# A change to a kernel

A Trainium2 kernel in raw Bass. Each change is traced through the code before it is run; then its result is given, and at the end why.

## The inputs

From the reference program:

~~~python
D_MODEL = 1024
BATCH = 1
SEQ = 512
DEPTH = 1
GRID_W = 64
CTX_LEN = 256
MIX_WIDTH = D_MODEL
RWKV_WIDTH = MIX_WIDTH // 2
HEAD_SIZE = 64
RWKV_HEADS = RWKV_WIDTH // HEAD_SIZE
FNET_WIDTH = MIX_WIDTH - RWKV_WIDTH
FNET_GROUPS = 8
FNET_GROUP_W = FNET_WIDTH // FNET_GROUPS
DECAY_LORA = 64
ICLR_LORA = 64
GATE_LORA = 128
N_DIR = 2
SHIFT_WIDTH = 3 * RWKV_WIDTH + N_DIR * (DECAY_LORA + ICLR_LORA + GATE_LORA)
IN_WIDTH = SHIFT_WIDTH + FNET_WIDTH
N_EXPERTS = 32
TOP_K = 4
D_FF = D_MODEL
SWIGLU_LIMIT = 7.0
SWIGLU_ALPHA = 1.702
EXPERT_BLOCK = 128
DEEPNORM_ALPHA = (2.0 * DEPTH) ** 0.25
DEEPNORM_BETA = (8.0 * DEPTH) ** -0.25
LN_EPS = 1e-5
GN_EPS = 64e-5
DEPTH_2 = 2
HEAD_DIM = 64
Q_BLOCK = 128
ROPE_THETA = 10000.0
EPS = 1e-6
NSA_HEADS = 8
NSA_KV_GROUPS = 2
NSA_CMP_LEN = 32
NSA_CMP_STRIDE = 16
NSA_CMP_HIDDEN = 128
NSA_SEL_LEN = 64
NSA_SEL_TOPK = 16
NSA_WINDOW = 512
FORCE_SCORE = 1e9
NSA_WIDTH = NSA_HEADS * HEAD_DIM
NSA_KV_WIDTH = NSA_KV_GROUPS * HEAD_DIM
def setup_inputs(seed=0):
    out = dict(first_inputs(seed))
    for name, value in second_inputs(seed + 1).items():
        if name != "x":
            out[name + "_2"] = value
    return out
def setup_inputs(seed=0):
    import zlib
    import numpy as np
    out = dict(_drawn_inputs(seed))
    spreads = {}
    factors = {'c_ctx': 2.88,
     'b_ada': 3.591,
     'w2_decay': 8.0,
     'a0': 3.39,
     'a2_iclr': 3.948,
     'r_k': 7.457,
     'k_k': 5.135,
     'k_a': 5.708,
     'gn_g': 8.0,
     'gn_b': 8.0,
     'b_fno': 8.0,
     'b_router': 8.0,
     'b1': 8.0,
     'b2': 8.0,
     'norm_g_2': 3.075,
     'mem_norm_g_2': 8.0,
     'nsa_q_norm_2': 8.0,
     'nsa_k_norm_2': 8.0,
     'cmp_pe_k_2': 8.0,
     'cmp_pe_v_2': 4.24,
     'fox_q_norm_2': 8.0,
     'fox_k_norm_2': 8.0,
     'mem_q_norm_2': 8.0,
     'mem_k_norm_2': 8.0}
    for name, (base, spread) in spreads.items():
        noise = np.random.default_rng([zlib.crc32(name.encode()), seed]).standard_normal(out[name].shape)
        drawn = base * np.exp(spread * noise) if base else spread * noise
        out[name] = __import__('jax').numpy.asarray(drawn.astype(out[name].dtype))
    for name, factor in factors.items():
        out[name] = (out[name] * factor).astype(out[name].dtype)
    return out
~~~

## The kernel

This version passes the check below. Parts that the changes do not touch are left out, as marked.

~~~python
from contextlib import ExitStack, contextmanager
import numpy as np
import concourse.bass as bass
from concourse import mybir
F32 = mybir.dt.float32
F32R = mybir.dt.float32r
I32 = mybir.dt.int32
U32 = mybir.dt.uint32
ALU = mybir.AluOpType
ACT = mybir.ActivationFunctionType
AX_X = mybir.AxisListType.X
P = 128
D = 1024
KD = D // P
SEQ = 512
# ... lines 16 to 22 left out
HS = 64
SHIFT = 2048
FN = 512
E = 32
TOPK = 4
CH = 64
# ... lines 29 to 34 left out
LIMIT = 7.0
SW_ALPHA = 1.702
# ... lines 37 to 45 left out
RING = 20
LATE_SLOTS = 4
EARLY = 9
RING_AT = 229344 - RING * 8192
# ... lines 50 to 109 left out
        at, where, parts = 0, {}, []
# ... lines 111 to 127 left out
def stage(nc, *names):
    keep = ExitStack()
    sems = [keep.enter_context(nc.semaphore(f"{n}_{LEFT['turn']}")) for n in names]
    for s in LEFT["sems"]:
        nc.gpsimd.sem_clear(s)
    with nc.Block() as block:
        yield (block, *sems)
    LEFT["keep"].close()
    LEFT["keep"], LEFT["sems"], LEFT["turn"] = keep, sems, 1 - LEFT["turn"]
# ... lines 137 to 144 left out
    shape = list(ap.shape)
    shape[axis] = n
# ... lines 147 to 175 left out
def front(nc, A, ps, T, Q, ring, first_weights, H, spill):
    S = T["s"]
    nq = 4
    ada_names = [f"ada_in{i}" for i in range(len(ring))]
    with stage(nc, *ada_names, "lat_in", "ctx_in", "tab_in", "col_in", "ln_in", "c_in", "w_first", "sig_ready", "wide_ready", "prod", "part_out",
               "cols", "mapped", "sel_ready", "var_ready", "root_ready", "scaled", "turned", "turned_out", "normed", "spilled", "hi_done", "lo_done",
               "dve_step", "pool_step") as sems:
        block, ada_in = sems[0], sems[1:1 + len(ring)]
# ... lines 184 to 216 left out
        def _(act):
# ... lines 218 to 245 left out
            for v, k in jobs:
                act.activation(result(v, k, "hi"), rows_at(v, k), ACT.Identity, bias=Q["map"][:, k, v:v + 1],
                               scale=Q["map"][:, KD + k, v:v + 1]).then_inc(hi_done, 1)
# ... lines 249 to 285 left out
                dve.tensor_tensor(x[:, t, :], x[:, t, :], Q["bias"][:, :], ALU.add).then_inc(normed, 1)
# ... lines 287 to 300 left out
                dve.tensor_tensor(result(v, k, "lo"), h, result(v, k, "hi").bitcast(F32), ALU.subtract).then_inc(lo_done, 1)
# ... lines 302 to 356 left out
def project_in(nc, A, bank, T, H, ring, whi, wlo, F, rows_out, cleared):
# ... lines 358 to 360 left out
    with stage(nc, *names, "mu_in", "mu_ready", "lat", "ctx", "padded", "kept", "dve_step", "padded_used", "shift_done", "squashed", "w_hi", "w_lo",
               "wf_zeroed", "tab_in", "par_in", "mix_in") as sems:
        block, w_in = sems[0], sems[1:1 + nb]
        mu_in, mu_ready, lat, ctx, padded, kept, dve_step, padded_used, shift_done, squashed, w_hi, w_lo, wf_zeroed, tab_in, par_in, mix_in = sems[1 + nb:]
# ... lines 365 to 398 left out
        def _(pe):
            for j in range(tiles):
# ... lines 401 to 403 left out
                high, low = whi[j % 2], wlo[j // 2 % nb][:, :, (j % 2) * P:(j % 2) * P + P]
# ... lines 405 to 414 left out
        def _(act):
# ... lines 416 to 422 left out
            for j in range(tiles):
# ... lines 424 to 448 left out
                act.activation(T["mT"][:, j, SEQ:ALLT], bank[2 * (j % 2) + 1][:, 0:CTX], ACT.Copy,
                               scale=T["mu"][:, 1, j:j + 1]).then_inc(kept, 1)
# ... lines 451 to 492 left out
    for part in range(2):
# ... lines 494 to 496 left out
        mm = pe.matmul(ps[:, bank, m * 256:(m + 1) * 256], rows[:, k, m * P:(m + 1) * P], weights[:, k, :, :].rearrange("p s d -> p (s d)"),
                       start=(k == 0), stop=(k == KD - 1))
    return mm
def keep_head(sp, kvrows, made, l, c, kept):
    for part in range(2):
        sp.dma_start(kvrows[l, part].rearrange("(m p) (h d) -> p m h d", p=P, h=4)[:, :, c, :], made[:, :, part * P:(part + 1) * P]).then_inc(kept, 16)
def rwkv_prepare(nc, A, ps, T, W, c, memt, kvrows, kv1_in):
    S = T["s"]
# ... lines 505 to 508 left out
    with stage(nc, "low", "sig", "sq_in", "sumsq", "capped", "root", "inverse", "spread", "exp_in", "exps", "rk_ready", "rk_sum",
# ... lines 510 to 528 left out
        def _(pe):
            cut = slice(c * P, (c + 1) * P)
            def lower(d, i):
                lo, hi = HS * d, HS * d + HS
# ... lines 533 to 616 left out
        def _(dve):
            done = Chain(dve, dve_step)
            done(dve.tensor_scalar(W["kk"][:, :], k, par[:, 6:7], None, ALU.mult))
# ... lines 620 to 642 left out
                dve.scalar_tensor_tensor(out=W["arow"][:, d, 0:2 * TT, 1, :], in0=chunked[0], scalar=par[:, 4 + d:5 + d],
                                         in1=chunked[1], op0=ALU.mult, op1=ALU.mult).then_inc(rk_ready, 1)
            dve.wait_ge(spread, 1)
            done(dve.tensor_tensor(W["kk"][:, :], W["kk"][:, :], wide(1), ALU.mult))
            for d in range(2):
# ... lines 648 to 652 left out
                for c2 in range(2):
                    mine, place = slice(CH * c2, CH * c2 + CH), slice(CH * (1 - c2), CH * (1 - c2) + CH)
                    last = dve.scalar_tensor_tensor(out=ar[:, :, 0, place], in0=tiles(W["kk"][:, :])[:, :, mine], scalar=-1.0,
                                                    in1=tiles(W["e1"][:, d, :])[:, :, mine], op0=ALU.mult, op1=ALU.mult)
# ... lines 657 to 667 left out
        to = T["mT"][:, c + 4 * i, 0:256 * n].rearrange("p (k n) -> p k n", k=n)
# ... lines 669 to 674 left out
def rwkv_chunks(nc, A, ps, T, W, c, memt, kv0_in):
    S = T["s"]
# ... lines 677 to 683 left out
    halves = [slice(0, HS), slice(HS, P)]
# ... lines 685 to 698 left out
    with stage(nc, "eyes", "scores", "masked", "seeded", "turned", "moved", "y_begun", "x_begun", "akv", "akv_out",
# ... lines 700 to 702 left out
        y_prod, y_out, x_prod, x_out, t_prod, t_out = (by_group[i * nq:(i + 1) * nq] for i in range(6))
# ... lines 704 to 890 left out
        def _(dve):
# ... lines 892 to 916 left out
            def tail(g):
# ... lines 918 to 926 left out
                for c2 in range(2):
                    mine = slice(4 * g + c2, 4 * g + 4, 2)
# ... lines 929 to 944 left out
        at = (4 + 2 * c + q) * 512
        for half in range(2):
            sp.dma_start(W["ada"][2 * q + half], w[:, 4 * half:4 * half + 4, at:at + 512]).then_inc(ada_in, 16)
    at = (4 + 2 * c) * 512
    sp.dma_start(W["adab"][:, :], A["b_ada"][:, at:at + 1024]).then_inc(ada_in, 16)
def rwkv_close(nc, A, ps, T, W, c, memt, kvrows, kv0_in, kv1_in, ada_in, mods, mods_kept):
    S = T["s"]
    order = [[LATCH + i for i in range(NCH - LATCH)] + list(range(LATCH)),
             [NCH - 1 - i for i in range(NCH - LATCH)] + [LATCH - 1 - i for i in range(LATCH)]]
    halves = [slice(0, HS), slice(HS, P)]
    GATES, SEEN, HEADS, MODS, SUMS, TURNED = 2, 4, 6, 0, 2, 7
    with stage(nc, "zeroed", "moved0", "moved1", "state0", "state1", "seen", "based", "gates", "gate_kept", "shaped", "var_in", "root", "rw", "turned",
# ... lines 957 to 1001 left out
                pool.tensor_tensor(W["part"][0:1, q, :], W["part"][0:1, q, :], W["adab"][:, q * 512:(q + 1) * 512], ALU.add).then_inc(part_full, 1)
# ... lines 1003 to 1055 left out
        def _(act):
# ... lines 1057 to 1068 left out
            for q in range(2):
                act.wait_ge(ada_sum, q + 1)
                act.activation(W["modrow"][:, q * 512:(q + 1) * 512], ps[0:1, SUMS + q, :], ACT.Copy, bias=1.0 if c == 2 else 0.0).then_inc(mod_row, 1)
            act.wait_ge(turned, 1)
            act.activation(T["mixT"][:, c, :], ps[:, TURNED, :], ACT.Copy).then_inc(mixed, 1)
            act.wait_ge(mixed, 1)
        @block.vector
        def _(dve):
# ... lines 1077 to 1085 left out
            for h in range(2):
                mine = W["yr"][:, :, :, h * HS:(h + 1) * HS].rearrange("p t d s -> p (t d) s")
# ... lines 1088 to 1102 left out
def fourier(nc, A, ps, T, B, Y, memt):
    F = T["b"]
    halves = SEQ // 2
    with stage(nc, "folded", "folded_out", "chan", "chan_out", "pos", "pos_out", "mem_in", "mg_in", "mt", "mt_out", "mean_in", "root", "memt_kept",
# ... lines 1107 to 1118 left out
        def _(dve):
# ... lines 1120 to 1129 left out
            dve.tensor_scalar(T["memrs"][:, :], T["memrs"][:, :], 1.0 / D, RMS_EPS, ALU.mult, ALU.add).then_inc(mean_in, 1)
# ... lines 1131 to 1179 left out
        def _(act):
# ... lines 1181 to 1188 left out
            for j in range(4):
                act.wait_ge(pos, j + 1)
                act.activation(B["spec"][:, j, 0:halves], ps[:, 4 + j, 0:halves], ACT.Identity, bias=B["bf"][:, j:j + 1]).then_inc(pos_out, 1)
def mix_out(nc, A, ps, T, spill, H, K, N, kvrows, mods, mods_kept):
    S = T["s"]
    with stage(nc, "w_in0", "w_in1", "w_in2", "w_in3", "x_in", "gate_in", "mod_in", "row_hi", "row_lo", "hi_done", "lo_done", "prod", "dve_step", "pool_step",
               "kv_in", "kv_mean", "kv_root") as sems:
        block, w_in, (x_in, gate_in, mod_in, row_hi, row_lo, hi_done, lo_done, prod, dve_step, pool_step, kv_in, kv_mean, kv_root) = sems[0], sems[1:5], sems[5:]
# ... lines 1197 to 1200 left out
        def _(sp):
            for q in range(4):
                n, part = q // 2, q % 2
                sp.dma_start(K["raw"][q][:, :, :], w[:, 4 * part:4 * part + 4, n * 512:(n + 1) * 512]).then_inc(w_in[q], 16)
# ... lines 1205 to 1208 left out
            sp.dma_start(N["g1"][:, :], mods[0, 0:D].partition_broadcast(P)).then_inc(gate_in, 16)
            sp.dma_start(x[:, :, :], spill[:, 0:4096].rearrange("p (t d) -> p t d", t=TT)).then_inc(x_in, 16)
            sp.dma_start(N["gain"][:, :], A["ln1_g"].partition_broadcast(P)).then_inc(mod_in, 16)
            sp.dma_start(N["bias"][:, :], A["ln1_b"].partition_broadcast(P)).then_inc(mod_in, 16)
            sp.dma_start(N["shift"][:, :], mods[0, D:2 * D].partition_broadcast(P)).then_inc(mod_in, 16)
            sp.dma_start(N["scale"][:, :], mods[0, 2 * D:3 * D].partition_broadcast(P)).then_inc(mod_in, 16)
# ... lines 1215 to 1220 left out
            done(pool.tensor_tensor(N["scale"][:, :], N["scale"][:, :], N["gain"][:, :], ALU.mult))
        @block.tensor
        def _(pe):
            pe.wait_ge(row_lo, 4)
            for q in range(4):
                n, part = q // 2, q % 2
                pe.wait_ge(lo_done, q + 1)
                for m in range(TT):
                    o, at = ps[:, 4 * n + m, :], slice(m * P, (m + 1) * P)
                    for k in range(4):
                        kk = 4 * part + k
# ... lines 1232 to 1238 left out
        def _(act):
            for j in range(4):
                act.activation(H["hi"][:, 2 * j:2 * j + 2, :], T["mixT"][:, 2 * j:2 * j + 2, :], ACT.Copy).then_inc(row_hi, 1)
            for q in range(4):
                act.wait_ge(w_in[q], 16)
                act.activation(K["hi"][q][:, :, :], K["raw"][q][:, :, :], ACT.Copy).then_inc(hi_done, 1)
# ... lines 1245 to 1247 left out
        def _(dve):
            done = Chain(dve, dve_step)
            for j in range(4):
                at = slice(2 * j, 2 * j + 2)
                dve.wait_ge(row_hi, j + 1)
                dve.tensor_tensor(H["lo"][:, at, :], T["mixT"][:, at, :], H["hi"][:, at, :].bitcast(F32), ALU.subtract).then_inc(row_lo, 1)
            for q in range(4):
                dve.wait_ge(hi_done, q + 1)
                dve.tensor_tensor(K["lo"][q][:, :, :], K["raw"][q][:, :, :], K["hi"][q][:, :, :].bitcast(F32), ALU.subtract).then_inc(lo_done, 1)
# ... lines 1257 to 1269 left out
            for n in range(2):
                cut = slice(n * 512, (n + 1) * 512)
                for m in range(TT):
                    dve.wait_ge(prod, TT * n + m + 1)
                    done(dve.tensor_tensor(N["gated"][:, m % 2, :], ps[:, 4 * n + m, :], N["g1"][:, cut], ALU.mult))
                    done(dve.scalar_tensor_tensor(out=x[:, m, cut], in0=x[:, m, cut], scalar=ALPHA, in1=N["gated"][:, m % 2, :], op0=ALU.mult, op1=ALU.add))
                    done(dve.bn_stats(six[:, m, n, :], x[:, m, cut]))
def settle(nc, A, ps, T, R, M, N, spill, rows_in, raw_in, stored, kmt):
    S = T["s"]
    JK = TT * TOPK
# ... lines 1280 to 1298 stand in the diff
                sp.wait_ge(kept, t + 1)
                sp.dma_start(spill[:, t * D:(t + 1) * D], x[:, t, :]).then_inc(saved, 16)
            sp.wait_ge(saved, 16 * TT)
        @block.gpsimd
        def _(pool):
            done = Chain(pool, pool_step)
            done(pool.memset(M["none"][:, :], 0))
            done(pool.memset(M["yrow"][:, :], 0.0))
            pool.wait_ge(h_ready, TT)
            for t in range(TT):
# ... lines 1309 to 1318 stand in the diff
                pe.wait_ge(h_ready, t + 1)
                if t >= 2:
                    pe.wait_ge(ht_out, t - 1)
                for k in range(KD):
                    mm = pe.transpose(ps[:, 2 * (t % 2) + k // 4, (k % 4) * P:(k % 4) * P + P], h[:, t, k * P:(k + 1) * P], S("ident"))
                mm.then_inc(turned, 1)
            def logits(t):
                pe.wait_ge(ht_out, t + 1)
                o = ps[:, 4, t * E:(t + 1) * E]
# ... lines 1328 to 1353 left out
            for tt in range(TT):
                last = pe.matmul(ps[:, 5, P:P + E], S("ones"), R["sel"][:, tt, :], start=(tt == 0), stop=(tt == TT - 1))
            last.then_inc(rank, 1)
            pe.wait_ge(gated, 1)
            for tt in range(TT):
                last = pe.transpose(ps[0:E, 6, tt * P:(tt + 1) * P], R["gates"][:, tt, :], S("ident"))
            last.then_inc(gt_turned, 1)
            pe.wait_ge(listed, 1)
            for j in range(JK):
                for lanes in (slice(0, 64), slice(64, P)):
# ... lines 1364 to 1366 left out
        def _(act):
            act.wait_ge(var_ready, 1)
            act.activation(mv[:, :, 1], mv[:, :, 1], ACT.Sqrt).then_inc(root_ready, 1)
# ... lines 1370 to 1372 left out
            act.wait_ge(scaled, 1)
            for t in range(TT):
                act.activation(x[:, t, :], x[:, t, :], ACT.Identity, scale=mv[:, t, 1:2], bias=N["minus"][:, t:t + 1]).then_inc(normed, 1)
            for t in range(TT):
                act.wait_ge(turned, t + 1)
                act.activation(N["hT"][:, :, t * P:(t + 1) * P], ps[:, 2 * (t % 2):2 * (t % 2) + 2, :].rearrange("p b (k s) -> p (b k) s", s=P),
                               ACT.Copy).then_inc(ht_out, 1)
                act.dma_start(rows_in[t * P:(t + 1) * P, :], h[:, t, :]).then_inc(stored, 16)
# ... lines 1381 to 1388 stand in the diff
            act.activation(T["g4"][:, :, :], T["g4"][:, :, :], ACT.Exp).then_inc(e4, 1)
            act.wait_ge(gt_turned, 1)
            act.activation(T["gT"][:, :], ps[0:E, 6, :], ACT.Copy).then_inc(gt_out, 1)
            act.wait_ge(gt_out, 1)
            act.wait_ge(kt_saved, 16 * LAYERS)
        @block.vector
        def _(dve):
# ... lines 1396 to 1398 left out
            dve.tensor_scalar(mv[:, :, 1], mv[:, :, 1], LN_EPS, None, ALU.add).then_inc(var_ready, 1)
            dve.wait_ge(root_ready, 1)
            done(dve.reciprocal(mv[:, :, 1], mv[:, :, 1]))
            dve.scalar_tensor_tensor(out=N["minus"][:, :], in0=mv[:, :, 0], scalar=-1.0, in1=mv[:, :, 1], op0=ALU.mult, op1=ALU.mult).then_inc(scaled, 1)
            for t in range(TT):
                dve.wait_ge(normed, t + 1)
                dve.tensor_tensor(h[:, t, :], x[:, t, :], N["scale"][:, :], ALU.mult).then_inc(taken, 1)
                dve.wait_ge(taken, t + 1)
                dve.tensor_tensor(h[:, t, :], h[:, t, :], N["shift"][:, :], ALU.add).then_inc(h_ready, 1)
# ... lines 1408 to 1412 left out
            dve.tensor_tensor(T["g4"][:, :, :], R["m8"][:, :, 0:TOPK], bc(R["m8"][:, :, 0], 2, TOPK), ALU.subtract).then_inc(top, 1)
# ... lines 1414 to 1430 left out
            done(dve.tensor_tensor(R["part"][:, :, :], R["eq"][:, :, :], bc(g4, 2, E), ALU.mult))
# ... lines 1432 to 1453 left out
                done(dve.tensor_reduce(dst, R["part"][:, :, :], AX_X, ALU.add))
# ... lines 1455 to 1457 left out
            done(dve.tensor_copy(T["slot"][:, :], R["row"][:, :]))
# ... lines 1459 to 1467 left out
            done(dve.tensor_tensor(pairs, place, bc(S("iota")[:, 0:E], 1, E), ALU.mult))
# ... lines 1469 to 1471 left out
            done(dve.tensor_scalar(R["list"][:, :], ps[:, 7, 0:MAXB], 2.0, S("halves")[:, 64:65], ALU.mult, ALU.add))
def piece_source(A, e, s):
    w1 = A["w1"][0, e].rearrange("(k p) n -> p k n", p=P)
    w2 = A["w2"][0, e].rearrange("(k p) n -> p k n", p=P)
    if s < 8:
        return w1[:, 2 * (s % 4):2 * (s % 4) + 2, (s // 4) * D:(s // 4 + 1) * D]
    return w2[:, 2 * (s - 8):2 * (s - 8) + 2, :]
def experts(nc, A, ps, T, R, M, raw_in, stored, cleared, gathered, rows_in, rows_out):
    S = T["s"]
    NP, NS, EU = 12, RING, RING // int(np.gcd(RING, 12))
    HT = 64
# ... lines 1483 to 1491 stand in the diff
            return r, lambda top=MAXB - 1: eng.snap(r, min_val=first, max_val=top)
        def blocks_of(eng, e):
            return eng.value_load(R["nblki"][0:1, bass.ds(e, 1)], min_val=1, max_val=SEQ // HT)
        def expert_at(eng, e):
            return eng.value_load(R["order"][0:1, bass.ds(e, 1)], min_val=0, max_val=E - 1)
        @block.sync
        def _(sp):
            r, now = counter(sp, "sp_blocks")
            def reload(e, j, count):
                sp.reg_add(r, r, blocks_of(sp, e))
                w = now(MAXB)
                for s in range(count):
                    slot, ahead = (NP * j + s) % NS, NS + s
                    if s == 0 or ahead % NP == 0:
                        source = expert_at(sp, e + ahead // NP)
                    sp.wait_ge(used, w * NP + s + 1)
                    sp.dma_start(M["raw"][:, (slot + LATE_SLOTS) % RING, :, :], piece_source(A, source, ahead % NP)).then_inc(raw_in[slot], 16)
            sp.wait_ge(gathered, 16)
            for g in range(EARLY, NS):
                if g == NP:
                    source = expert_at(sp, 1)
                sp.dma_start(M["raw"][:, (g + LATE_SLOTS) % RING, :, :], piece_source(A, 0 if g < NP else source, g % NP)).then_inc(raw_in[g], 16)
            whole = (E * NP - NS) // NP // EU
            with sp.Fori(0, whole) as i:
                for j in range(EU):
                    reload(i * EU + j, j, NP)
            for e in range(whole * EU, E):
                left = E * NP - NS - NP * e
                if left > 0:
                    reload(e, e % EU, min(NP, left))
        @block.gpsimd
        def _(pool):
            r, now = counter(pool, "pool_blocks")
            def gather(w):
                pool.wait_ge(stored, 16 * TT)
                pool.wait_ge(indexed, w + 1)
# ... lines 1528 to 1565 stand in the diff
                    w = now()
                    def piece(s):
                        slot, turn_no = (NP * j + s) % NS, (NP * j + s) // NS
                        pe.wait_ge(raw_in[slot], i * (16 * EU * NP // NS) + (16 * turn_no + 16))
                        for k in range(2):
                            kk = 2 * (s % 4) + k
                            for h in range(2):
                                part = slice(HT * h, HT * h + HT)
                                if s < 8:
# ... lines 1575 to 1581 stand in the diff
                        for i2 in range(2):
                            o, x = ps[:, ROWS_T, (2 * p + i2) * P:(2 * p + i2 + 1) * P], M["arow"][:, p, i2 * P:(i2 + 1) * P]
                            if p:
                                mm = pe.transpose(o, x, S("ident"))
                                continue
                            for part in (slice(0, HT), slice(HT, P)):
                                mm = pe.matmul(o[part, :], x[:, part], S("ident"), start=True, stop=True)
                        mm.then_inc(at, 1)
                    pe.wait_ge(x_out, w + 1)
# ... lines 1591 to 1596 left out
                    piece(6)
                    turn_act(0)
                    piece(7)
                    pe.wait_ge(y_out, w + 1)
                    pe.wait_ge(at_out, 2 * w + 1)
                    piece(8)
# ... lines 1603 to 1622 stand in the diff
            def write(at_row):
                for h in range(2):
                    act.dma_start(rows_out[bass.ds(at_row, HT), h * 512:(h + 1) * 512], M["yrow"][HT * h:HT * h + HT, :]).then_inc(written, 16)
            def rows_turned(w):
                act.wait_ge(turned, w + 2)
                act.activation(M["xT"][:, :, :].rearrange("p (b k) s -> p k b s", b=2), ps[:, TURNED, :].rearrange("p (k b s) -> p k b s", k=4, b=2), ACT.Copy).then_inc(x_out, 1)
            act.wait_ge(cleared, 64)
            write(0)
            rows_turned(0)
            with act.Fori(0, E) as e:
                with act.Fori(0, blocks_of(act, e)) as _:
# ... lines 1634 to 1640 stand in the diff
                        dst = M["aT"][:, 4 * p:4 * p + 4, :].rearrange("p (h i) s -> p i h s", h=2)
                        act.activation(dst, src, ACT.Copy).then_inc(at_out, 1)
                    sigmoid(0)
                    act_out(0)
                    sigmoid(1)
                    act_out(1)
                    rows_turned(w + 1)
                    act.wait_ge(written, w * 32 + 32)
                    act.wait_ge(used, w * NP + 2 * NP)
                    act.activation(M["yrow"][:, :], ps[:, OUT, :], ACT.Copy).then_inc(y_out, 1)
                    act.wait_ge(y_out, w + 2)
                    write(w * HT)
                    act.reg_add(r, r, 1)
            act.wait_ge(written, now(MAXB) * 32 + 32)
            act.activation(M["yrow"][:, 0:1], M["yrow"][:, 0:1], ACT.Copy)
# ... lines 1656 to 1669 stand in the diff
                        dve.wait_ge(mixed, w * 4 + 2 * p + 2)
                        dve.wait_ge(sig, 2 * w + p + 1)
                        dve.tensor_tensor(M["arow"][:, p, :], li, M["arow"][:, p, :], ALU.mult).then_inc(acted, 1)
                    swiglu(0)
                    swiglu(1)
                    dve.reg_add(r, r, 1)
def combine(nc, A, ps, T, x, G, spill, rows, rows_out, mods):
    S = T["s"]
    with stage(nc, "x_in", "par_in", "b2_in", "weighed", "summed", "var_ready", "root_ready", "dve_step") as (
            block, x_in, par_in, b2_in, weighed, summed, var_ready, root_ready, dve_step):
        @block.sync
        def _(sp):
            sp.dma_start(G["b2"][:, :], A["b2"][0]).then_inc(b2_in, 16)
            sp.dma_start(G["gate"][:, :], mods[0, 3 * D:4 * D].partition_broadcast(P)).then_inc(par_in, 16)
            sp.dma_start(x[:, :, :], spill[:, 0:4096].rearrange("p (t d) -> p t d", t=TT)).then_inc(x_in, 16)
            sp.dma_start(G["gain"][:, :], A["ln2_g"][0].partition_broadcast(P)).then_inc(par_in, 16)
            sp.dma_start(G["bias"][:, :], A["ln2_b"][0].partition_broadcast(P)).then_inc(par_in, 16)
        @block.gpsimd
        def _(pool):
            for j in range(TT * TOPK):
                pool.indirect_dma_start(G["row"][:, j, :], None, rows_out, bass.IndirectOffsetOnAxis(ap=T["slot"][:, j:j + 1], axis=0)).then_inc(rows[j // TOPK], 16)
        @block.tensor
        def _(pe):
# ... lines 1693 to 1698 left out
            for tt in range(TT):
# ... lines 1700 to 1704 left out
                mm.then_inc(summed, 1)
# ... lines 1706 to 1708 left out
        def _(act):
            for t in range(TT):
                act.wait_ge(var_ready, t + 1)
                act.activation(mv[:, t, 1:2], mv[:, t, 1:2], ACT.Sqrt).then_inc(root_ready, 1)
        @block.vector
        def _(dve):
            done = Chain(dve, dve_step)
            def add_rows(t):
# ... lines 1717 to 1720 left out
                dve.wait_ge(summed, t + 1)
# ... lines 1722 to 1726 left out
                dve.tensor_scalar(mv[:, t, 1:2], mv[:, t, 1:2], LN_EPS, None, ALU.add).then_inc(var_ready, 1)
            def norm(t):
                dve.wait_ge(root_ready, t + 1)
# ... lines 1730 to 1732 left out
                done(dve.tensor_tensor(x[:, t, :], x[:, t, :], G["bias"][:, :], ALU.add))
# ... lines 1734 to 1740 left out
def project_z(nc, A, l, ps, T, L, x, X, ss, Z, silu, sg, sq, r, hi_t, lo_t, raw, hi, lo):
    S = T["s"]
# ... lines 1743 to 1752 left out
    normed = [(place[n][:, :, a:b].rearrange("p t (h s) -> p t h s", s=size), gains, size) for n, a, b, gains, size in (
        (0, 0, 512, [(0, 8, L["qg"][:, :])], HS), (1, 256, 512, [(0, 2, L["kg"][:, 1, :]), (2, 2, L["kg"][:, 2, :])], HS),
        (2, 0, 512, [(0, 8, L["fqg"][:, :])], HS), (3, 0, 512, [(0, 8, L["fkg"][:, :])], HS), (4, 0, 512, [(0, 4, L["mqg"][:, :])], P))]
    turned = [place[0].rearrange("p t (h s) -> p t h s", s=HS), place[1][:, :, 128:512].rearrange("p t (h s) -> p t h s", s=HS)]
    count = parts * len(pieces)
    landed = {q: 16 * sum(len(pieces[p // parts]) for p in range(q % nr, q + 1, nr)) for q in range(count)}
    with stage(nc, *[f"raw_in{i}" for i in range(nr)], "hi_done", "lo_done", "used", "prod", "prod_out", "sig", "silu_out", "mean_in", "root", "dve_step",
               "gain_in", "rest_in", "sums", "row_mean", "row_root", "h_ready", "h_turned", "row_hi", "row_lo") as sems:
        block, raw_in, rest = sems[0], sems[1:1 + nr], sems[1 + nr:]
        hi_done, lo_done, used, prod, prod_out, sig, silu_out, mean_in, root, dve_step = rest[:10]
        gain_in, rest_in, sums, row_mean, row_root, h_ready, h_turned, row_hi, row_lo = rest[10:]
# ... lines 1764 to 1766 left out
        def _(sp):
            sp.dma_start(X["ng"][:, :], A["norm_g_2"][l].partition_broadcast(P)).then_inc(gain_in, 16)
            for q in range(count):
# ... lines 1770 to 1776 left out
                for a, b in pieces[n]:
                    sp.dma_start(raw[q % nr][:, :, to:to + b - a], w[:, step * part:step * part + step, a:b]).then_inc(raw_in[q % nr], 16)
                    to += b - a
        @block.tensor
        def _(pe):
            for t in range(TT):
                pe.wait_ge(h_ready, t + 1)
# ... lines 1784 to 1786 left out
            for q in range(count):
                n, part = q // parts, q % parts
                pe.wait_ge(lo_done, q + 1)
                for m in range(4):
# ... lines 1791 to 1798 left out
                    for k in range(step):
                        kk = step * part + k
# ... lines 1801 to 1813 left out
                last.then_inc(used, 1)
# ... lines 1815 to 1817 left out
        def product_done(eng, n, m):
            if m < 3:
                eng.wait_ge(prod, n * 3 + m + 1)
            else:
                eng.wait_ge(used, (n + 1) * parts)
        @block.scalar
        def _(act):
            def high(q):
                act.wait_ge(raw_in[q % nr], landed[q])
                if q >= nh:
                    act.wait_ge(used, q - nh + 1)
# ... lines 1829 to 1835 left out
                act.activation(hi[q % nh][cut], raw[q % nr][cut], ACT.Copy).then_inc(hi_done, 1)
# ... lines 1837 to 1847 left out
            for q in range(count):
# ... lines 1849 to 1855 left out
                if q % parts == parts - 1:
                    for m in range(4):
# ... lines 1858 to 1862 left out
                        else:
# ... lines 1864 to 1866 left out
                            act.activation(sg[:, j % 2, :], ps[:, (n % 2) * 4 + m, :], ACT.Sigmoid).then_inc(sig, 1)
        @block.vector
        def _(dve):
# ... lines 1870 to 1878 left out
            def scaled(j):
# ... lines 1880 to 1953 left out
    S = T["s"]
# ... lines 1955 to 2061 left out
def attention(nc, ps, T, Z, units, outs, loads=()):
    S = T["s"]
    NB = 3
    with stage(nc, "scores", "top", "expd", "normed", "pt", "pt_out", "pv", "o_out", "dve_step", "loaded") as (
# ... lines 2066 to 2078 left out
        def _(pe):
            def score(i):
# ... lines 2081 to 2085 left out
                for e in range(len(jobs[0])):
                    for x in range(2):
                        a, b, lo, hi = jobs[x][e]
# ... lines 2089 to 2171 left out
                    dve.tensor_tensor(o["to"], o["from"], o["silu"], ALU.mult).then_inc(o_out, 1)
def turn_and_forget(nc, ps, bank, T, Z, L, groups):
    S = T["s"]
    F_BANK = 4
    with stage(nc, "turned", "evac_v", "evac_a", "eased", "sq", "logf", "cum", "blank", "cum_out", "low_out", "dve_step") as (
# ... lines 2177 to 2226 left out
        def _(dve):
# ... lines 2228 to 2247 left out
            for at, sign in rows:
                high = Z["cc"][0:8, sign, :].bitcast(F32)
# ... lines 2250 to 2257 left out
def finish(nc, A, ps, T, U, l, x, oT, raw, hi, lo):
# ... lines 2259 to 2267 left out
    with stage(nc, *[f"raw_in{i}" for i in range(nr)], "hi_done", "lo_done", "used", "gates", "branch", "sg", "mul", "o_hi", "o_lo", "summed",
               "u_turned", "u_hi", "u_lo", "out_used", "out_prod", "out_added", "dve_step") as sems:
        block, raw_in, rest = sems[0], sems[1:1 + nr], sems[1 + nr:]
        (hi_done, lo_done, used, gates, branch, sg, mul, o_hi, o_lo, summed, u_turned, u_hi, u_lo, out_used, out_prod, out_added, dve_step) = rest
# ... lines 2272 to 2296 left out
        def _(pe):
# ... lines 2298 to 2301 left out
            def merged(q, tt):
# ... lines 2303 to 2312 left out
                for k in range(4):
                    kk, at = base + k, slice(tt * P, (tt + 1) * P)
# ... lines 2315 to 2327 left out
            def out_piece(i):
# ... lines 2329 to 2331 left out
                for k, m in order:
                    kk, at = 4 * part + k, slice(m * P, (m + 1) * P)
# ... lines 2334 to 2363 left out
        def _(act):
            def high(q):
# ... lines 2366 to 2393 left out
        def _(dve):
# ... lines 2395 to 2404 left out
            def gated(q, tt):
# ... lines 2406 to 2417 left out
                else:
                    dve.tensor_tensor(u, u, U["tmp"][:, :], ALU.add).then_inc(summed, 1)
                    dve.wait_ge(summed, n * TT + tt + 1)
# ... lines 2421 to 2430 left out
            for i, c in enumerate(ORDER):
                dve.wait_ge(o_hi, i + 1)
                dve.tensor_tensor(U["ol"][:, c:c + 2, :], oT[:, c:c + 2, :], U["oh"][:, c:c + 2, :].bitcast(F32), ALU.subtract).then_inc(o_lo, 1)
# ... lines 2434 to 2460 left out
def split_ring(s, sb, tag, place, step, n):
    raw = [place[:, step * i:step * i + step, :] for i in range(12 // step)]
    hi = [sb(s, f"{tag}hi{i}", [P, step, 512], F32R) for i in range(n)]
    lo = [sb(s, f"{tag}lo{i}", [P, step, 512], F32R) for i in range(n)]
# ... lines 2465 to 2472 left out
def program(nc, A, out):
# ... lines 2474 to 2480 left out
    with ExitStack() as top:
        def sb(ctx, name, shape, dt=F32):
            return ctx.enter_context(nc.sbuf_tensor(name, shape, dt))
        top.enter_context(nc.allow_non_contiguous_dma(reason="vectors of a few thousand elements, channel by partition"))
        psum = top.enter_context(nc.psum_tensor("ps", [P, 8, 512], F32))
        ps = psum[:, :, :]
# ... lines 2487 to 2503 left out
        N = {"stats": sb(top, "stats1", [P, 96]), "minus": sb(top, "minus1", [P, TT])}
        at = RING_AT + (LATE_SLOTS + EARLY) * 8192
        for n, shape in {"kvr": [P, 2 * LAYERS, 512], "x1": [P, TT, D], "hT": [P, KD, SEQ], "gain": [P, D], "bias": [P, D], "scale": [P, D], "shift": [P, D]}.items():
            N[n] = nc.alloc_sbuf_tensor_at("mid_" + n, shape, F32, offset=at)
            at += 4 * int(np.prod(shape[1:]))
        with ExitStack() as mix:
# ... lines 2510 to 2513 left out
            with ExitStack() as mt:
# ... lines 2515 to 2523 left out
                with ExitStack() as ft:
# ... lines 2525 to 2533 left out
                    with ExitStack() as one:
# ... lines 2535 to 2541 left out
                        with ExitStack() as s:
                            Q = {n: sb(s, "fr_" + n, shape) for n, shape in {
# ... lines 2544 to 2567 left out
                with ExitStack() as s:
# ... lines 2569 to 2582 left out
                    for c in range(4):
# ... lines 2584 to 2588 left out
                        with ExitStack() as q:
                            for n, shape in {"m": [P, 3, 8, 256], "xy": [P, 3, 2, 512]}.items():
                                W[n] = sb(q, f"unit{c}_" + n, shape)
                            rwkv_chunks(nc, A, ps, T, W, c, memt, kv0_in)
                        with ExitStack() as q:
                            for n, shape in {"states": [P, 2, NCH, HS], "base": [P, 1024], "mean": [P, 16], "var": [P, 16], "big": [P, 1024],
                                             "gate": [P, 1024], "kvout0": [P, 2, 2 * P], "ada3": [P, 4, 512],
                                             "part": [P, 2, 512], "adab": [1, 1024]}.items():
# ... lines 2597 to 2599 left out
            with ExitStack() as s:
                H = {n: sb(s, "mix_" + n, [P, KD, SEQ], F32R) for n in ("hi", "lo")}
                raw_at = nc.sbuf_base
                K = {"raw": [sb(s, f"o_raw{i}", [P, 4, 512]) for i in range(4)],
                     "lo": [nc.alloc_sbuf_tensor_at(f"o_lo{i}", [P, 4, 512], F32R, offset=raw_at + 8192 * i) for i in range(4)],
                     "hi": [sb(s, f"o_hi{i}", [P, 4, 512], F32R) for i in range(4)]}
                for n, shape in {"g1": [P, D], "both": [P, D], "gated": [P, 2, 512], "mkg": [P, LAYERS, P], "kr": [P, 16]}.items():
                    N[n] = sb(s, "mo_" + n, shape)
                mix_out(nc, A, ps, T, spill, H, K, N, kvrows, mods, mods_kept)
        x = sb(top, "x", [P, TT, D])
        raw_in = [top.enter_context(nc.semaphore(f"raw_in{i}")) for i in range(RING)]
        stored = top.enter_context(nc.semaphore("rows_stored"))
        with ExitStack() as route:
            T["g4"] = sb(route, "g4", [P, TT, TOPK])
            T["slot"] = sb(route, "row_slot", [P, TT * TOPK], U32)
# ... lines 2615 to 2625 stand in the diff
                                     "where": [P, TT * TOPK, MAXB], "first": [P, E], "key": [P, E], "place": [P, E, E], "pairs": [P, E, E], "row": [P, TT * TOPK], "rank": [P, TT * TOPK], "blk": [P, TT * TOPK], "low": [P, TT * TOPK], "over": [P, E, 8], "nblk": [P, E],
                                     "who": [P, TT * TOPK, 64]}.items():
                        R[n] = sb(s, "rt_" + n, shape)
# ... lines 2629 to 2637 stand in the diff
                G = {n: sb(s, "c_" + n, shape) for n, shape in {"row": [P, TT * TOPK, D], "weight": [P, TT * TOPK, P], "gate": [P, D], "gain": [P, D], "bias": [P, D], "b2": [E, D],
                                                                "stats": [P, 96]}.items()}
                combine(nc, A, ps, T, x, G, spill, rows, rows_out, mods)
        T["mask"] = sb(top, "mask", [P, 2, P], F32R)
        T["headrow"] = sb(top, "headrow", [P, 8], F32R)
        with stage(nc, "copied") as (block, copied):
# ... lines 2644 to 2657 left out
def layer(nc, A, ps, bank, T, x, l, sb, kvrows, kmt):
    S = T["s"]
    ident = S("ident")
    with ExitStack() as lay:
        L = {n: sb(lay, "ly_" + n, shape) for n, shape in {
            "qg": [P, HS], "kg": [P, 3, HS], "fqg": [P, HS], "fkg": [P, HS], "mqg": [P, P], "fb": [P, 8]}.items()}
# ... lines 2664 to 2667 left out
        with ExitStack() as zs:
# ... lines 2669 to 2697 left out
            halves = [oT[:, 0:4, :].rearrange("p a b -> p (a b)").rearrange("p (l h) -> p l h", h=P), late[:, :].rearrange("p (l h) -> p l h", h=P)]
# ... lines 2699 to 2716 left out
            with ExitStack() as fox:
# ... lines 2718 to 2722 left out
                for c in range(4):
                    outs.append(result(c, 4 + c))
                    for i in range(TT):
                        n = (i + 1) * P
                        unit = {"n": n, "gate": None, "out": c, "joint": None, "lanes": []}
                        for side in range(2):
                            at, h = slice(HS * side, HS * side + HS), 2 * c + side
                            pick = T["headrow"][at, h:h + 1]
# ... lines 2731 to 2805 left out
~~~

## The check

Each version is built for the chip and then run in the instruction-level simulator with its race detector on. The run must end, and the outputs must be finite and agree with the reference within bounds. A version can fail by a data race, a semaphore race, a deadlock, NaN or inf, wrong values, a read of memory that it has not written, or a refusal by the build. The simulator fills memory that was never written with NaN and refuses most reads of bytes that still belong to an earlier tile.

## Change 1, to the kernel above

~~~diff
--- before.py
+++ after.py
@@ -1280,19 +1280,16 @@
     x, h = N["x1"], N["hrow"]
     mv = N["stats"][:, 0:2 * TT].rearrange("p (t s) -> p t s", s=2)
     six = N["stats"][:, 16:16 + 12 * TT].rearrange("p (t h s) -> p t h s", h=2, s=6)
-    with stage(nc, "b_in", "var_ready", "root_ready", "scaled", "normed", "taken", "h_ready", "kept", "saved", "turned", "ht_out", "high", "pool_step",
+    with stage(nc, "var_ready", "root_ready", "scaled", "normed", "taken", "h_ready", "kept", "saved", "turned", "ht_out", "pool_step",
                "in_", "logit", "logit_out", "top", "e4", "sel", "gated", "rank", "gt_turned", "gt_out", "listed", "list_prod", "dve_step",
                "kt", "kt_out", "kt_saved") as (
-            block, b_in, var_ready, root_ready, scaled, normed, taken, h_ready, kept, saved, turned, ht_out, high, pool_step,
+            block, var_ready, root_ready, scaled, normed, taken, h_ready, kept, saved, turned, ht_out, pool_step,
             in_, logit, logit_out, top, e4, sel, gated, rank, gt_turned, gt_out, listed, list_prod, dve_step,
             kt, kt_out, kt_saved):
         @block.sync
         def _(sp):
             sp.dma_start(R["wr"][:, :, :], A["w_router"][0].rearrange("(k p) e -> p k e", p=P)).then_inc(in_, 16)
             sp.dma_start(R["br"][:, :], A["b_router"]).then_inc(in_, 16)
-            b1 = A["b1"][0].rearrange("e (p h n) -> h e p n", p=2, h=2)
-            for i in range(4):
-                sp.dma_start(N["b1r"][E * i:E * i + E, :].rearrange("e (p n) -> e p n", p=2), b1[i // 2]).then_inc(b_in, 16)
             for g in range(EARLY):
                 sp.dma_start(M["raw"][:, (g + LATE_SLOTS) % RING, :, :], piece_source(A, g // 12, g % 12)).then_inc(raw_in[g], 16)
             for t in range(TT):
@@ -1309,10 +1306,6 @@
                 done(pool.tensor_tensor(x[:, t, :], x[:, t, :], N["gain"][:, :], ALU.mult))
                 pool.tensor_tensor(x[:, t, :], x[:, t, :], N["bias"][:, :], ALU.add).then_inc(kept, 1)
                 pool.wait_ge(kept, t + 1)
-            pool.wait_ge(high, 1)
-            for i in (1, 3):
-                lo = slice(E * i, E * i + E)
-                done(pool.tensor_tensor(M["b12"][lo, :], N["b1r"][lo, :], M["b12"][lo, :].bitcast(F32), ALU.subtract))
         @block.tensor
         def _(pe):
             def turn_rows(t):
@@ -1381,8 +1374,6 @@
             act.wait_ge(kt_out, 2 * LAYERS)
             for l in range(LAYERS):
                 act.dma_start(kmt[l].rearrange("p h t -> p (h t)"), N["kmT"][:, l * 1024:(l + 1) * 1024]).then_inc(kt_saved, 16)
-            act.wait_ge(b_in, 64)
-            act.activation(M["b12"][:, :], N["b1r"][:, :], ACT.Copy).then_inc(high, 1)
             act.wait_ge(logit, 1)
             act.activation(R["lg"][:, :, :], ps[:, 4, 0:TT * E].rearrange("p (t e) -> p t e", e=E), ACT.Copy).then_inc(logit_out, 1)
             act.wait_ge(top, 1)
@@ -1483,9 +1474,9 @@
     TURNED, ROWS_T = 4, 3
     WIDE = (0, 1)
     OUT = 2
-    with stage(nc, "used", "indexed", "picked", "bias_done", "turned", "x_out", "biased", "mixed", "sig", "acted", "at", "at_out",
+    with stage(nc, "used", "indexed", "bias_in", "ready", "spread", "turned", "x_out", "summed", "biased", "mixed", "sig", "acted", "at", "at_out",
                "y_out", "written") as (
-            block, used, indexed, picked, bias_done, turned, x_out, biased, mixed, sig, acted, at, at_out, y_out, written):
+            block, used, indexed, bias_in, ready, spread, turned, x_out, summed, biased, mixed, sig, acted, at, at_out, y_out, written):
         def counter(eng, name, first=0):
             r = eng.alloc_register(name)
             eng.reg_mov(r, first)
@@ -1528,38 +1519,31 @@
                 pool.indirect_dma_start(M["xrow"][:, :], None, rows_in.rearrange("t (h d) -> (t h) d", h=2), bass.IndirectOffsetOnAxis(ap=M["index"][:, :], axis=0)).then_inc(gathered, 16)
             with pool.Fori(0, E) as e:
                 mine = expert_at(pool, e)
+                pool.wait_ge(spread, e + 1)
+                first_bias = A["b1"][0, mine].rearrange("(p h n) -> h p n", p=2, h=2)
+                for part in range(2):
+                    pool.dma_start(M["biasrow"][32 * part:P:64, :].rearrange("h (p n) -> h p n", p=2), first_bias).then_inc(bias_in, 16)
                 with pool.Fori(0, blocks_of(pool, e)) as _:
                     w = now()
                     pool.wait_ge(turned, w + 1)
                     pool.tensor_tensor(M["index"][:, :], R["list"][:, bass.ds(w, 1)], M["none"][:, :], ALU.add).then_inc(indexed, 1)
                     gather(w)
-                    pool.wait_ge(bias_done, w + 1)
-                    pool.tensor_tensor(M["pick"][:, :], S("eye32")[:, bass.ds(mine, 1)].to_broadcast([P, P]), S("halves"),
-                                       ALU.mult).then_inc(picked, 1)
                     pool.reg_add(r, r, 1)
             w = now(MAXB)
             pool.wait_ge(turned, w + 1)
             pool.tensor_tensor(M["index"][:, :], R["list"][:, 0:1], M["none"][:, :], ALU.add).then_inc(indexed, 1)
             gather(w)
-            pool.wait_ge(bias_done, w + 1)
-            pool.tensor_tensor(M["pick"][:, :], S("eye32")[:, 0:1].to_broadcast([P, P]), S("halves"), ALU.mult).then_inc(picked, 1)
         @block.tensor
         def _(pe):
             r, now = counter(pe, "pe_blocks")
             pe.sem_inc(used, NP)
             pe.sem_inc(turned, 1)
-            pe.sem_inc(bias_done, 1)
             pe.sem_inc(y_out, 1)
             def turn_rows(w):
                 pe.wait_ge(gathered, w * 16 + 16)
                 for k in range(KD // 2):
                     mm = pe.transpose(ps[:, TURNED, k * P:(k + 1) * P], M["xrow"][:, k * P:(k + 1) * P], S("ident"))
                 mm.then_inc(turned, 1)
-            def bias(w):
-                pe.wait_ge(picked, w + 1)
-                for p in range(2):
-                    mm = pe.matmul(ps[:, WIDE[p], :], M["pick"][:, :], M["b12"][:, p * 512:(p + 1) * 512], start=True, stop=False)
-                mm.then_inc(bias_done, 1)
             def expert(i, j):
                 e = i * EU + j
                 with pe.Fori(0, blocks_of(pe, e)) as _:
@@ -1575,7 +1559,7 @@
                                     o, x = ps[part, WIDE[s // 4], :], M["xT"][:, kk, :]
                                 else:
                                     o, x = ps[part, OUT, :], M["aT"][:, kk, :]
-                                mm = pe.matmul(o, x, M["raw"][:, (slot + LATE_SLOTS) % RING, k, h * 512:(h + 1) * 512], start=(s >= 8 and kk == 0), stop=(kk == 7))
+                                mm = pe.matmul(o, x, M["raw"][:, (slot + LATE_SLOTS) % RING, k, h * 512:(h + 1) * 512], start=(kk == 0), stop=(kk == 7))
                         mm.then_inc(used, 1)
                     def turn_act(p):
                         pe.wait_ge(acted, 2 * w + p + 1)
@@ -1603,20 +1587,16 @@
                     piece(9)
                     turn_act(1)
                     turn_rows(w + 1)
-                    bias(w + 1)
                     pe.wait_ge(at_out, 2 * w + 2)
                     piece(10)
                     piece(11)
                     pe.reg_add(r, r, 1)
             turn_rows(0)
-            bias(0)
             with pe.Fori(0, E // EU) as i:
                 for j in range(EU):
                     expert(i, j)
             for j in range(E % EU):
                 expert(E // EU, j)
-            for p in range(2):
-                pe.matmul(ps[:, WIDE[p], :], M["pick"][:, :], M["b12"][:, p * 512:(p + 1) * 512], start=False, stop=True)
         @block.scalar
         def _(act):
             r, now = counter(act, "act_blocks")
@@ -1634,7 +1614,7 @@
                     w = now()
                     def sigmoid(p):
                         act.wait_ge(biased, 2 * w + p + 1)
-                        act.activation(M["arow"][:, p, :], M["gl"][:, p, 0, :], ACT.Sigmoid, scale=SW_ALPHA).then_inc(sig, 1)
+                        act.activation(M["arow"][:, p, :], M["gl"][:, p, 0:512:2], ACT.Sigmoid, scale=SW_ALPHA).then_inc(sig, 1)
                     def act_out(p):
                         act.wait_ge(at, 2 * w + p + 1)
                         src = ps[:, ROWS_T, 2 * p * P:2 * (p + 1) * P].rearrange("p (i h s) -> p i h s", i=2, h=2)
@@ -1656,14 +1636,21 @@
         @block.vector
         def _(dve):
             r, now = counter(dve, "dve_blocks")
+            dve.memset(M["biasrow"][:, :], 0.0).then_inc(spread, 1)
             with dve.Fori(0, E) as e:
+                dve.wait_ge(bias_in, e * 32 + 32)
+                dve.memset(M["one"][:, :], 1.0).then_inc(ready, 1)
+                dve.stream_shuffle(M["bias"][:, :], M["biasrow"][:, :], [0] * 32).then_inc(spread, 1)
+                dve.wait_ge(spread, e + 2)
                 with dve.Fori(0, blocks_of(dve, e)) as _:
                     w = now()
                     def swiglu(p):
                         dve.wait_ge(used, w * NP + NP + 4 * p + 4)
-                        gl, li = M["gl"][:, p, 0, :], M["gl"][:, p, 1, :]
-                        dve.tensor_scalar(gl, ps[:, WIDE[p], 0:511:2], LIMIT, None, ALU.min).then_inc(biased, 1)
-                        dve.tensor_scalar(li, ps[:, WIDE[p], 1:512:2], LIMIT, -LIMIT, ALU.min, ALU.max).then_inc(mixed, 1)
+                        u, gl, li = M["gl"][:, p, :], M["gl"][:, p, 0:512:2], M["gl"][:, p, 1:512:2]
+                        dve.tensor_tensor(u, ps[:, WIDE[p], :], M["bias"][:, p * 512:(p + 1) * 512], ALU.add).then_inc(summed, 1)
+                        dve.wait_ge(summed, 2 * w + p + 1)
+                        dve.tensor_scalar(gl, gl, LIMIT, None, ALU.min).then_inc(biased, 1)
+                        dve.tensor_scalar(li, li, LIMIT, -LIMIT, ALU.min, ALU.max).then_inc(mixed, 1)
                         dve.wait_ge(biased, 2 * w + p + 1)
                         dve.wait_ge(mixed, w * 4 + 2 * p + 1)
                         dve.scalar_tensor_tensor(out=li, in0=li, scalar=1.0, in1=gl, op0=ALU.add, op1=ALU.mult).then_inc(mixed, 1)
@@ -2615,11 +2602,10 @@
             T["gT"] = sb(route, "gT", [E, SEQ])
             with ExitStack() as moe:
                 R = {"nblki": sb(moe, "nblki", [P, E], I32), "order": sb(moe, "order", [P, E], I32), "list": sb(moe, "list", [P, MAXB], U32)}
-                M = {"raw": nc.alloc_sbuf_tensor_at("raw", [P, RING, 2, D], F32, offset=RING_AT), "b12": sb(moe, "ex_b12", [P, D], F32R),
+                M = {"raw": nc.alloc_sbuf_tensor_at("raw", [P, RING, 2, D], F32, offset=RING_AT), "bias": sb(moe, "ex_bias", [P, D]),
                      "none": sb(moe, "ex_none", [P, 1], U32), "yrow": sb(moe, "ex_yrow", [P, 512])}
                 with ExitStack() as s:
                     N["hrow"] = x
-                    N["b1r"] = sb(s, "b1r", [P, D])
                     N["kmT"] = sb(s, "st_kmT", [P, LAYERS * 1024])
                     for n, shape in {"wr": [P, KD, E], "br": [1, E], "lg": [P, TT, E], "m8": [P, TT, 8], "i4f": [P, TT, TOPK], "sum4": [P, TT],
                                      "sel": [P, TT, E], "gates": [P, TT, E], "eq": [P, TT * TOPK, E], "part": [P, TT * TOPK, E],
@@ -2629,9 +2615,10 @@
                     R["i8"] = sb(s, "rt_i8", [P, TT, 8], U32)
                     settle(nc, A, ps, T, R, M, N, spill, rows_in, raw_in, stored, kmt)
                 with ExitStack() as s:
-                    for n, shape in {"arow": [P, 2, 256], "gl": [P, 2, 2, 256], "xrow": [P, 512], "xT": [P, KD, 64], "aT": [P, KD, 64]}.items():
+                    for n, shape in {"arow": [P, 2, 256], "gl": [P, 2, 512], "xrow": [P, 512], "xT": [P, KD, 64], "aT": [P, KD, 64]}.items():
                         M[n] = sb(s, "ex_" + n, shape)
-                    M["pick"] = sb(s, "ex_pick", [P, P], F32R)
+                    M["biasrow"] = sb(s, "ex_biasrow", [P, D])
+                    M["one"] = sb(s, "ex_one", [P, 1])
                     M["index"] = sb(s, "ex_index", [P, 1], U32)
                     experts(nc, A, ps, T, R, M, raw_in, stored, cleared, gathered, rows_in, rows_out)
             with ExitStack() as s:
~~~

### Trace

1. Hunks in order.
- `settle` stage: drops `b_in` and `high`.
- `settle` SP: drops the four `b1r` loads.
- `settle` Pool: drops the `high` wait and the `b12` subtracts.
- `settle` ACT: drops the `b_in` wait and the `b12` copy.
- `experts` stage: drops `picked` and `bias_done`; adds `bias_in`, `ready`, `spread`, `summed`.
- Pool: per expert, waits on `spread` and issues two DMAs into `biasrow`; the `pick` writes go.
- PE: `bias()` and its waits go; `start=(kk == 0)` now also covers banks 0 and 1; the closing matmuls go.
- ACT: the sigmoid reads `gl[:, p, 0:512:2]`.
- DVE: memset of `biasrow`, memset of `one`, a shuffle into `bias`, and an add from PSUM into `gl`.
- Allocation: `bias`, `biasrow` [P, D], `one` [P, 1], `gl` [P, 2, 512]; `b12`, `b1r` and `pick` go.

2. Removed `settle` waits. `b_in` guarded only `b1r`, and `high` guarded only `b12` and Pool's read of `b1r`; both tiles are gone. Pool now ends on `pool.wait_ge(kept, t + 1)`, and ACT goes from the `kmt` stores to `act.wait_ge(logit, 1)`. The name list and the unpacking each lose the same two entries.

3. Shape of the bias DMA. `b1[0, mine]` has 2048 elements, and `"(p h n) -> h p n"` gives [2, 2, 512]. The destination `biasrow[32 * part:P:64, :]` is partitions 0 and 64 for part 0, and 32 and 96 for part 1, viewed as [2, 2, 512]. Shapes agree, both sides are fp32, and partitions come from dim 0 only.
Is a partition step of 64 legal? The Trainium skill, "SBUF — State Buffer", demands a one-row step in dim 0 for compute-engine operands. Its DMA rule concerns partition steps in later dims, and here the later steps are 512 and 1 inside the row. A refusal of a stepped dim 0 on a DMA is not stated, so this stays a minor doubt.

4. Values after the shuffle. `stream_shuffle(..., [0] * 32)` copies lane 0 of each 32-partition group across that group. Partitions 0-63 take row h=0 (from 0 and 32), and 64-127 take h=1 (from 64 and 96). The matmul writes `ps[part, WIDE[s // 4], :]` with weight columns `(s // 4) * D + h * 512 + n`, and `bias[:, p * 512 + n]` on half h is `b1[p * 1024 + h * 512 + n]`. These match. The memset covers the partitions that no DMA writes, so the shuffle reads only written bytes.

5. Counts on `spread` and `bias_in`.
- Memset: `spread` = 1. Pool e=0 waits ≥1 and issues two DMAs, so `bias_in` reaches 32.
- DVE e=0 waits ≥32, shuffles (`spread` = 2) and waits ≥2. Pool e=1 waits ≥2.
- e=15: Pool ≥16, DVE `bias_in` ≥512, `spread` ≥17.
- e=31: Pool ≥32, DVE ≥1024, `spread` ≥33.

Can a later pair fill `bias_in` early? Pair e+1 is issued only after `pool.wait_ge(spread, e + 1)`, which the shuffle of e satisfies, and that shuffle follows DVE's wait. Only the pair's total is waited on. The same Pool wait orders the overwrite of `biasrow` after the shuffle's read.

6. Deadlock. Take one block per expert. Pool e=1 needs shuffle 0, which needs only `bias_in` = 32, issued before any block. Pool then issues the pair and `gather(1)`, which PE needs for `turn_rows(1)` at the end of block 0. DVE e=1 needs `bias_in` ≥64, already issued by then. Pool at e+1 needs shuffle e, which DVE reaches after its swiglus of expert e−1. Those need PE pieces of that block, which need from Pool only work that it issued earlier, its gathers among it. No cycle forms.

7. `bias` is single-buffered. Can shuffle e+1 overwrite it under the adds of expert e? The add carries `.then_inc(summed, 1)` and is followed by `dve.wait_ge(summed, 2 * w + p + 1)`: 1 and 2 at w=0, 11 and 12 at w=5. Both adds finish before the loop ends. `dve.wait_ge(spread, e + 2)` orders the reads after the shuffle.

8. `ready` and `one`. `ready` is incremented 32 times and no printed line waits on it. `one` is never read, so the question is write after write between memset e and memset e+1. DVE waits on `spread` ≥ e+2, raised by the shuffle that directly follows memset e. The Trainium skill, "PSUM — Partial Sum Buffer", states that the VectorE queue is strict FIFO. The memset is one element ahead of a 1024-element shuffle, and a waited semaphore lies between the two memsets. Nothing waits on the memset's own `ready`, so the order rests on the later instruction's completion. That leaves a residual doubt.

9. PSUM accumulation. `kk = 2 * (s % 4) + k` is 0 at s=0, 4 and 8, so each bank gets `start=True` once per half. The same page says a first matmul clears bits only in the quadrants it writes. Half h=0 covers quadrants 0-1 and h=1 covers 2-3, so neither clears the other. The `OUT` bank follows this reasoning too. No group stays open at the end, so the closing matmuls are not needed.

10. Overwrite of banks 0 and 1 against DVE's read. The first write of block w+1 moves from `bias(w + 1)` to `piece(0)` and `piece(4)`. PE has passed `pe.wait_ge(acted, 2 * w + p + 1)` in `turn_act(1)`, which is `acted` ≥ 2w+2. DVE raises that after waiting on `summed` for both p. The read side is `dve.wait_ge(used, w * NP + NP + 4 * p + 4)`: 16 and 20 at w=0, after pieces 3 and 7 with the seed of 12. For block 0 the banks have no earlier user in this stage.

11. `gl` in place.
- The add into `u` at w+1 overwrites bytes last read by the sigmoid and the final multiply of w. It waits on `used` ≥ 12(w+1)+16, raised by matmuls issued after PE waited for `acted` ≥ 2w+2. `acted` follows `dve.wait_ge(sig, 2 * w + p + 1)`, so both reads are complete.
- The two clamps run back to back on even and odd fp32 columns. Their address ranges interleave but their bytes are disjoint.
- The `scalar_tensor_tensor` writes odd columns while ACT reads even ones after `biased`. Again no byte is shared.
- It waits for `biased` ≥ 2w+p+1 and `mixed` ≥ 4w+2p+1 first. `mixed` still gets two increments per p.
- The add has one PSUM input and one SBUF input, which VectorE permits.

12. Removed PE and Pool waits. `picked` and `bias_done` guarded only `pick`. `index` remains ordered by `pool.wait_ge(turned, w + 1)`, and `gather` keeps `indexed`. Pool's last action is still `gather(w)`, which `turn_rows(w + 1)` waits for.

13. Space. `bias` replaces `b12` at 4096 B. The experts scope gains 4096 + 2048 + 4 − 512 B, about 5.6 KiB, and the settle scope loses 4096 B. The experts scope is near 17 KiB, while the settle scope it replaces holds `place`, `pairs`, `kmT` and more, so the new tiles fit in space already used. The stage goes from 14 to 16 semaphores.

14. Weighing. No fault is certain on any schedule. The doubts, in order, are the `one` memsets ordered only through `spread`, the interleaved strided accesses to `gl`, and the stepped-partition DMA. The riskiest new data access is the refill of `biasrow` against the shuffle, closed by `pool.wait_ge(spread, e + 1)`. The version should pass.

Verdict before the run: it passes the check (chance of passing: 66 in 100).

### Result

The version passed the check. It also gave the right result on a Trainium2 chip.

## Why change 1 passed

A near version read memory that it had not written, or went out of bounds:

~~~text
RuntimeError: Attempt to read data for sbuf tensor ex_biasrow (id: 227) accessed memory that's potentially conflicting with
  - rt_eq (line 2469, 
~~~

From that version to this one:

~~~diff
--- before.py
+++ after.py
@@ -1475,7 +1475,7 @@
     WIDE = (0, 1)
     OUT = 2
-    with stage(nc, "used", "indexed", "bias_in", "spread", "turned", "x_out", "summed", "biased", "mixed", "sig", "acted", "at", "at_out",
+    with stage(nc, "used", "indexed", "bias_in", "ready", "spread", "turned", "x_out", "summed", "biased", "mixed", "sig", "acted", "at", "at_out",
                "y_out", "written") as (
-            block, used, indexed, bias_in, spread, turned, x_out, summed, biased, mixed, sig, acted, at, at_out, y_out, written):
+            block, used, indexed, bias_in, ready, spread, turned, x_out, summed, biased, mixed, sig, acted, at, at_out, y_out, written):
         def counter(eng, name, first=0):
             r = eng.alloc_register(name)
@@ -1514,5 +1514,4 @@
         def _(pool):
             r, now = counter(pool, "pool_blocks")
-            pool.sem_inc(spread, 1)
             def gather(w):
                 pool.wait_ge(stored, 16 * TT)
@@ -1638,6 +1637,8 @@
         def _(dve):
             r, now = counter(dve, "dve_blocks")
+            dve.memset(M["biasrow"][:, :], 0.0).then_inc(spread, 1)
             with dve.Fori(0, E) as e:
                 dve.wait_ge(bias_in, e * 32 + 32)
+                dve.memset(M["one"][:, :], 1.0).then_inc(ready, 1)
                 dve.stream_shuffle(M["bias"][:, :], M["biasrow"][:, :], [0] * 32).then_inc(spread, 1)
                 dve.wait_ge(spread, e + 2)
@@ -2618,4 +2619,5 @@
                         M[n] = sb(s, "ex_" + n, shape)
                     M["biasrow"] = sb(s, "ex_biasrow", [P, D])
+                    M["one"] = sb(s, "ex_one", [P, 1])
                     M["index"] = sb(s, "ex_index", [P, 1], U32)
                     experts(nc, A, ps, T, R, M, raw_in, stored, cleared, gathered, rows_in, rows_out)
~~~

The place most exposed is `dve.stream_shuffle(M["bias"][:, :], M["biasrow"][:, :], [0] * 32)`. Its input names all 128 partitions, while the two DMAs into `M["biasrow"][32 * part:P:64, :]` write only partitions 0, 64, 32 and 96. The deciding rule is the check's: the simulator refuses most reads of bytes that still belong to an earlier tile.

The near version seeded `spread` with `pool.sem_inc(spread, 1)` and had no memset of `biasrow`. The other 124 partitions still belonged to tiles of the closed `settle` scope, and the message names a read of `ex_biasrow` conflicting with `rt_eq`. The printed part of the message names no instruction; the shuffle is the only printed reader.

`dve.memset(M["biasrow"][:, :], 0.0).then_inc(spread, 1)` writes the whole tile under its own name. Its increment replaces the seed, so `pool.wait_ge(spread, e + 1)` at e=0 holds the first DMAs until the zeros have landed, and `dve.wait_ge(bias_in, e * 32 + 32)` holds the shuffle behind those DMAs. At later trips the same Pool wait keeps the refill behind the previous shuffle.

The `M["one"]` memset does not touch `biasrow` and likely plays no part; no run of a version with the `biasrow` memset but without the `M["one"]` memset is shown. With mask `[0] * 32` the stale partitions likely never reach `bias`, so harm on a chip is unlikely; no chip run of the near version is shown.

The trace in hindsight. Two steps hold a false statement, and neither touches the outcome. Step 13 adds 2048 B that no new tile takes: `gl` is 4096 B per partition both as [P, 2, 2, 256] and as [P, 2, 512], so the experts scope gains 4096 + 4 − 512 = 3588 B, about 3.5 KiB, and its printed tiles come to 16392 B, about 16 KiB. Step 12 says that Pool's last action is still `gather(w)`, but before the change it was the write of `pick`. Step 4 decided it by naming the memset as the writer of the partitions no DMA fills, which is the read the near version was refused; step 5 supplied the ordering through `spread` and `bias_in`.

The result settles the doubts in step 14: the build took the partition step of 64 on a DMA, and the race detector accepted both the `one` memsets and the interleaved `gl` columns. The chip run also gave right values.

Step 4 assumed the shuffle's 32-partition grouping, which no printed line defines. Step 13 argued space without a total, since allocations are left out. The order of pieces 0 to 5, used in steps 6 and 10, lies in left-out lines.

To carry over. When a new tile takes space freed by a closed scope and DMAs fill only some of its partitions, compare the partitions written with those the reader's access pattern names. Then check that a whole-tile write under the new name is ordered by a semaphore before those DMAs.
